# A change to a kernel

A Trainium2 kernel in raw Bass. Each change is traced through the code before it is run; then its result is given, and at the end why.

## The inputs

From the reference program:

~~~python
D_MODEL = 1024
BATCH = 1
SEQ = 512
DEPTH = 1
D_CONV = D_MODEL
CONV_WIDTH = 3
HEAD_DIM = 64
N_HEADS = D_MODEL // HEAD_DIM
N_KV_HEADS = N_HEADS // 8
GROUP = N_HEADS // N_KV_HEADS
WINDOW = 128
BLOCK = 128
N_BUCKETS = 32
MAX_DISTANCE = 128
D_FF = 4 * D_MODEL
EPS = 1e-6
NEG_INF = -1e30
Q_COLS = N_HEADS * HEAD_DIM
KV_COLS = N_KV_HEADS * HEAD_DIM
IN_COLS = 3 * D_CONV + Q_COLS + 2 * KV_COLS + 2 * D_MODEL
SPLITS = (D_CONV, 2 * D_CONV, 3 * D_CONV,
          3 * D_CONV + Q_COLS,
          3 * D_CONV + Q_COLS + KV_COLS,
          3 * D_CONV + Q_COLS + 2 * KV_COLS,
          3 * D_CONV + Q_COLS + 2 * KV_COLS + D_MODEL)
kernel_name = "hybrid_conv_swa_gated_block"
_drawn_inputs = setup_inputs
def setup_inputs(seed: int = 0) -> dict:
    key = jax.random.key(seed)
    ks = jax.random.split(key, 14)
    f32 = jnp.float32
    nrm = lambda k, shape, scale: jax.random.normal(k, shape, f32) * scale
    return {
        "x": nrm(ks[0], (BATCH, SEQ, D_MODEL), 1.0),
        "attn_norm_g": 1.0 + nrm(ks[1], (DEPTH, D_MODEL), 0.05),
        "w_in": nrm(ks[2], (DEPTH, D_MODEL, IN_COLS), D_MODEL ** -0.5),
        "conv_w": nrm(ks[3], (DEPTH, CONV_WIDTH, D_CONV), CONV_WIDTH ** -0.5),
        "w_conv_out": nrm(ks[4], (DEPTH, D_CONV, D_MODEL), D_CONV ** -0.5),
        "attn_sinks": nrm(ks[5], (DEPTH, N_HEADS), 0.5),
        "rel_bias": nrm(ks[6], (N_BUCKETS, N_HEADS), 0.5),
        "w_attn_out": nrm(ks[7], (DEPTH, Q_COLS, D_MODEL), Q_COLS ** -0.5),
        "w_o": nrm(ks[8], (DEPTH, D_MODEL, D_MODEL), D_MODEL ** -0.5),
        "mlp_norm_g": 1.0 + nrm(ks[9], (DEPTH, D_MODEL), 0.05),
        "w_up": nrm(ks[10], (DEPTH, D_MODEL, D_FF), D_MODEL ** -0.5),
        "w_down": nrm(ks[11], (DEPTH, D_FF, D_MODEL), D_FF ** -0.5),
        "final_norm_g": 1.0 + nrm(ks[12], (D_MODEL,), 0.05),
    }
def setup_inputs(seed=0):
    import zlib
    import numpy as np
    out = dict(_drawn_inputs(seed))
    spreads = {}
    factors = {'attn_sinks': 8.0}
    for name, (base, spread) in spreads.items():
        noise = np.random.default_rng([zlib.crc32(name.encode()), seed]).standard_normal(out[name].shape)
        drawn = base * np.exp(spread * noise) if base else spread * noise
        out[name] = __import__('jax').numpy.asarray(drawn.astype(out[name].dtype))
    for name, factor in factors.items():
        out[name] = (out[name] * factor).astype(out[name].dtype)
    return out
~~~

## The kernel

This version passes the check below. Parts that the changes do not touch are left out, as marked.

~~~python
from contextlib import ExitStack
import numpy as np
import concourse.bass as bass
from concourse import mybir
F32 = mybir.dt.float32
F32R = mybir.dt.float32r
ALU = mybir.AluOpType
ACT = mybir.ActivationFunctionType
P = 128
D = 1024
T = 512
KT = D // P
TB = T // P
HEADS, KV, HD = 16, 2, 64
# ... lines 15 to 18 left out
SCALE = HD ** -0.5
COL_B, COL_C, COL_X, COL_Q = 0, D, 2 * D, 3 * D
COL_KV = 4 * D
# ... lines 22 to 34 stand in the diff
    ratio = np.log(np.maximum(n, exact).astype(np.float32) / exact) / np.log(MAX_DIST / exact)
# ... lines 36 to 56 stand in the diff
    return s > WO and s % 2 == 1
# ... lines 58 to 74 left out
    before = [m for m in range(n) if slots[m] == slots[n]]
# ... lines 76 to 97 left out
def frees(engine, half, t):
    return sum(FREES[KINDS[x]][half] == engine for x in range(t + 1))
class Pass:
    def __init__(self, reg, first, end):
        self.reg, self.first, self.end = reg, first, end
def at(f, x, step, it):
    if isinstance(it, int):
        return f(x + step * it)
    v = [f(x + step * i) for i in range(it.first, it.end)]
    slope = v[1] - v[0]
    assert all(b - a == slope for a, b in zip(v, v[1:]))
    return it.reg * slope + (v[0] - slope * it.first)
def keys_of(n):
    return ((1,), P) if isinstance(n, int) and n == 0 else ((0, 1), 0)
def index(it):
    return it if isinstance(it, int) else it.reg
def first_of(it):
    return it if isinstance(it, int) else it.first
def build(nc, x, attn_norm_g, w_in, conv_w, w_conv_out, attn_sinks, rel_bias, w_attn_out, w_o,
          mlp_norm_g, w_up, w_down, final_norm_g, out):
    ctx = ExitStack()
    with ctx:
        base = -(-nc.sbuf_base // 64) * 64
        top = [base]
        def place(name, shape, dt=F32, offset=None):
            size = 4 * int(np.prod(shape[1:]))
            if offset is None:
                offset = top[0]
                top[0] = -(-(offset + size) // 64) * 64
            return nc.alloc_sbuf_tensor_at(name, shape, dt, offset=offset)
        ring_at = top[0]
        raw = [place(f"raw{i}", [P, 1024]) for i in range(4)]
        wgt = [place(f"wgt{i}", [P, 2, 2048], F32R) for i in range(3)]
# ... lines 131 to 134 left out
        qa = place("qa", [P, KT, T])
        y = place("y", [P, KT, T])
        one_at = top[0]
        bias = place("bias", [P, HEADS, 2 * P])
        qs = place("qs", [P, KT, 2, P], F32R)
        khi = place("khi", [P, KV, T], F32R)
        vnat = place("vnat", [P, TB, KV * HD])
        xn = place("xn", [P, TB, D], offset=one_at)
# ... lines 143 to 146 left out
        two_at = top[0]
        klo = place("klo", [P, KV, T], F32R)
# ... lines 149 to 161 left out
        ty_at = top[0]
        ty = place("ty", [P, 2, T])
        rbc = place("rbc", [P, TB, P], offset=ty_at + 4 * T)
        zc11, zc12, zc22 = (place(n, [P, 4, 2 * P], offset=o) for n, o in
# ... lines 166 to 172 stand in the diff
        home_at = [ring[7], ring[3], ring[1], ring[6], one[2], one[3], ring[4],
                   ring[1], qa_at + BUF, qa_at, ring[2], ring[7], ring[6], two[3], qa_at + 2 * BUF]
        high_at = [ring[5], ring[0]]
# ... lines 176 to 181 left out
        h2_sum = [place(f"h2_sum{i}", [P, 4, 2 * P], offset=o + BUF // 2) for i, o in enumerate(h2_at)]
        h2_a11, h2_a12, h2_a21, h2_a22 = (place(n, [P, 4, 2 * P], offset=o) for n, o in (
            ("h2_a11", h2_at[M5]), ("h2_a12", h2_at[M3]), ("h2_a21", h2_at[M7]), ("h2_a22", h2_at[N4] + BUF // 2)))
# ... lines 185 to 192 stand in the diff
        rbt = place("rbt", [HEADS, BUCKETS])
# ... lines 194 to 201 left out
        rms = place("rms", [P, 2, TB])
# ... lines 203 to 212 left out
        g1, g2 = 0, KT
        bias_rows = nc.dram_tensor("bias_rows", (HEADS, 3 * P), F32)
        h_sums = nc.dram_tensor("h_sums", (4, 2, P, 8 * P), F32)
        pair = [ctx.enter_context(nc.psum_tensor(f"pair{i}", [P, 2, T], F32)) for i in range(4)]
        bank = [pair[i // 2][:, i % 2, :] for i in range(8)]
        def region(s, i):
# ... lines 219 to 225 stand in the diff
        raw_in = [sem(f"raw_in{i}") for i in range(4)]
# ... lines 227 to 229 left out
        hi_ready, lo_ready = sem("hi_ready"), sem("lo_ready")
        half_ready = [sem(f"half_ready{j}") for j in range(2)]
        free_act = [sem(f"free_act{j}") for j in range(2)]
        free_dve = [sem(f"free_dve{j}") for j in range(2)]
        ident_step, zeroed, ext_step = sem("ident_step"), sem("zeroed"), sem("ext_step")
# ... lines 235 to 241 stand in the diff
                                                    ("qk_ready", "logits", "shift_ready", "exp_ready"))
# ... lines 243 to 248 left out
        hs_step, hs_split, hs_ready, hs_out = (sem(n) for n in ("hs_step", "hs_split", "hs_ready", "hs_out"))
# ... lines 250 to 276 left out
        def f32(ap):
            return ap.bitcast(F32)
        def cols(start, size):
            return bass.ds(start, size)
# ... lines 281 to 284 left out
        def weights(s, kh, nh):
            if s <= WO:
                w, row, col = (w_in, w_in, w_conv_out, w_attn_out, w_o)[s], 0, (COL_GC, COL_GA, 0, 0, 0)[s]
                kh = 1 - kh if s == WO else kh
            elif is_up(s):
                w, row, col = w_up, 0, D * ((s - WO) // 2)
            else:
                w, row, col = w_down, KT * ((s - WO) // 2 - 1), 0
            return w.rearrange("(k p) n -> p k n", p=P)[:, cols(row + 4 * kh, 4), col + 512 * nh:col + 512 * nh + 512]
# ... lines 294 to 299 stand in the diff
            return t[:, 4 * j:4 * j + 4, 2 * P * i:2 * P * i + 2 * P]
# ... lines 301 to 331 left out
        def four(r):
            return pair[r][:, :, :].rearrange("p a (b n) -> p (a b) n", b=2)
# ... lines 334 to 340 left out
        def _(sp):
            def load_chunk(c, step, it, src):
# ... lines 343 to 346 left out
                if backs[0] is not None:
                    wait_apart(sp, lo_ready, at(lambda v: v - min(backs) + 1, c, step, it))
                dst = raw[n][:, :].rearrange("p (k n) -> p k n", k=src.shape[1])
                sp.dma_start(dst, src).then_inc(raw_in[n], 16)
            def load_t(s, step, it, w, col):
# ... lines 352 to 375 stand in the diff
                sp.dma_start(home_rows(home_of(s, name)), weights(s, kh, nh)).then_inc(done, 16)
# ... lines 377 to 442 left out
        def _(pool):
            g = nc.gpsimd
            g.memset(ident[:, :], 0.0).then_inc(ident_step, 1)
# ... lines 446 to 449 left out
            pool.wait_ge(x_in[TB - 1], 16)
# ... lines 451 to 457 stand in the diff
            for b in range(BUCKETS):
                dist = np.flatnonzero(bucket == b)
                m0, n = 2 * P - 1 - int(dist[-1]), len(dist)
# ... lines 461 to 471 stand in the diff
                    g.affine_select(out=pt[:, part, 0, :], in_=pt[:, part, 1, :], compare_op=ALU.is_ge, fill=0.0, base=-P,
                                    pattern=[[0, 4], [1, P]], channel_multiplier=1).then_inc(pt_masked, 1)
            def add_t3(s):
                pool.wait_ge(b12_in, 16 * s) if s else pool.wait_ge(t3_base, 16)
                if s == GA:
                    pool.wait_ge(hs_in[HS.index(M7)], 32)
                pool.dma_start(home_rows(home_of(s, "T3")), weights(s, 1, 1), accum_op=ALU.add).then_inc(t3_in, 16)
# ... lines 479 to 514 left out
        def _(pe):
            mm = nc.tensor.matmul
            def transposed_strip(s, step, it, t, tstep, rhs, hooks={}):
                first = first_of(it)
                w = wgt[weight_slot(s + step * first)][:, :, :].rearrange("p c (k n) -> p c k n", k=KT)
                quarters = [(j, e) for j in range(2) for e in range(2)]
                for q, (j, e) in enumerate(quarters):
                    if e == 0 and t + tstep * first > 0:
                        who = FREES[KINDS[t - 1 + tstep * first]][j]
                        wait(pe, (free_act if who == "A" else free_dve)[j],
                             at(lambda v: frees(who, j, v), t - 1, tstep, it))
                    if j == 0:
                        wait(pe, lo_ready, at(lambda v: 2 * v + e + 1, s, step, it))
                    for k in range(4 * e, 4 * e + 4):
                        half = cols(j * P, P)
                        wh, wl = w[:, 0, k, half], w[:, 1, k, half]
                        mm(bank[j][:, :], wh, rhs[:, 0, k, :], start=(k == 0), stop=False)
                        mm(bank[j][:, :], wh, rhs[:, 1, k, :], start=False, stop=False)
                        last = mm(bank[j][:, :], wl, rhs[:, 0, k, :], start=False, stop=(k == KT - 1))
                    if e == 1:
                        last.then_inc(half_ready[j], 1)
                    for f in hooks.get(q, ()):
                        f()
# ... lines 538 to 559 left out
            def values(n, qd):
# ... lines 561 to 564 left out
                kg = qd // 2
                steps = [(kb, part) for kb in reversed(keys_of(n)[0]) for part in range(2)]
                for e, (kb, part) in enumerate(steps):
                    if e == 2:
                        wait(pe, pt_masked, 8 * n + (2 * qd - 6))
# ... lines 570 to 638 stand in the diff
# ... lines 639 to 643 left out
            def residual_transposes(i, j, r):
                for k in range(4):
                    for b in range(2):
                        last = nc.tensor.transpose(four(r)[:, k, b * P:(b + 1) * P],
# ... lines 648 to 824 left out
        def _(act):
# ... lines 826 to 831 left out
            def hi_chunks(s, step=0, it=0, chunks=(0, 1)):
                s1 = s + step * first_of(it)
                for e in chunks:
                    c, c1 = 2 * s + e, 2 * s1 + e
                    wait(act, raw_in[raw_slot(c1)], at(lambda v: 16 * raw_uses(v), c, 2 * step, it))
                    if e == 0:
                        slot_free(s - 2, step, it)
                    a(wgt[weight_slot(s1)][:, 0, 1024 * e:1024 * e + 1024], raw[raw_slot(c1)][:, :],
                      ACT.Copy).then_inc(hi_ready, 1)
            act.dma_start(prow[0:KT, :], attn_norm_g.rearrange("a (k p) -> (a k) p", p=P)).then_inc(rows_in, 16)
            act.dma_start(prow[KT:2 * KT, :], mlp_norm_g.rearrange("a (k p) -> (a k) p", p=P)).then_inc(rows_in, 16)
# ... lines 843 to 885 stand in the diff
                act.wait_ge(free_act[0], frees("A", 0, S_MIX - 1))
                for par in range(2):
                    half = slice(HD * par, HD * par + HD)
                    a(qs[half, :, par, ::-1], qa[half, :, cols(n * P, P)], ACT.Copy).then_inc(qs_hi, 1)
            def stage_values(n):
# ... lines 891 to 893 left out
                for kb in keys_of(n)[0]:
                    last = a(vs[:, kb, :, 0, :], block_values(n, kb), ACT.Copy)
# ... lines 896 to 909 left out
            def high_part(s, i):
# ... lines 911 to 918 left out
                elif n == 1:
                    act.wait_ge(lo_ready, 2 * S_OUT)
                else:
                    wait_used(act, *divmod(n - 2, 7))
                a(high[n % 2][:, :], home_raw[home_of(s, name)][:, :], ACT.Copy).then_inc(m_hi, 1)
            def mixer_block(n, it, before):
# ... lines 925 to 927 left out
                hi_chunks(S_MIX + 1, 3, it)
# ... lines 929 to 935 stand in the diff
                hi_chunks(S_MIX + 2, 3, it)
# ... lines 937 to 1232 left out
            act.dma_start(out[rows_of(3), 512:D], res[:, 3, 512:D]).then_inc(out_done, 16)
        @block.vector
        def _(dve):
            v = nc.vector
            def lo_chunks(s, step=0, it=0, chunks=(0, 1)):
                s1 = s + step * first_of(it)
                for e in chunks:
                    wait(dve, hi_ready, at(lambda w: 2 * w + e + 1, s, step, it))
# ... lines 1241 to 1328 stand in the diff
                    wait(dve, qs_hi, 2 * n + (par + 1))
                    v.tensor_tensor(qs[other, :, par, ::-1], qa[half, :, cols(n * P, P)], f32(qs[half, :, par, ::-1]),
                                    ALU.subtract).then_inc(qs_ready, 1)
# ... lines 1332 to 1365 left out
            def probs_lo(n, qd):
                wait(dve, pt_hi, 4 * n + (qd + 1))
                v.tensor_tensor(pt[:, 1, 1, :], bank[B_PT][:, :], f32(pt[:, 0, 1, :]), ALU.subtract).then_inc(pt_ready, 1)
            def attention_out(n, qd):
                wait_apart(dve, low_out, 4 * n + (qd + 1))
                for par in range(2):
                    hi, lo = (t[0:HD, 256 * par:256 * par + 256].rearrange("p (a n) -> p a n", a=2)[:, :, ::-1]
                              for t in (bank[B_PV], pv_low))
# ... lines 1374 to 1383 stand in the diff
                for i in (1, 0):
                    dve.wait_ge(conv1, n * 6 + (3 * j + 2 - i))
# ... lines 1386 to 1392 stand in the diff
            def sum_t2(s):
# ... lines 1394 to 1400 left out
                v.tensor_tensor(t2, b11, t3, ALU.add).then_inc(t_sum, 1)
# ... lines 1402 to 1825 left out
~~~

## The check

Each version is built for the chip and then run in the instruction-level simulator with its race detector on. The run must end, and the outputs must be finite and agree with the reference within bounds. A version can fail by a data race, a semaphore race, a deadlock, NaN or inf, wrong values, a read of memory that it has not written, or a refusal by the build. The simulator fills memory that was never written with NaN and refuses most reads of bytes that still belong to an earlier tile.

## Change 1, to the kernel above

~~~diff
--- before.py
+++ after.py
@@ -22,13 +22,15 @@
 COL_GC = COL_KV + 2 * KV * HD
 COL_GA = COL_GC + D
 SC = 256
-S_KV, S_Q = 0, 1
-S_MIX = S_Q + 4
+S_KV = 0
+S_MIX = 1
 S_OUT = S_MIX + 3 * 4
 STAGES = 13
 GC, GA, CO, AO, WO = range(5)
 M1, N2, M6, M5, M7, M3, N4 = range(7)
 MOVING = ("B11", "B21", "T2", "T1", "T3", "B22", "T4")
+H_SUMS = {M6: 0, M5: 1, M7: 2, M3: 3}
+LATE_TILES = (0, 1, 4, 5, 2, 3, 6, 7)
 def t5_bucket(dist):
     n = np.maximum(dist, 0)
     exact = BUCKETS // 2
@@ -36,21 +38,19 @@
     large = np.minimum(exact + (ratio * (BUCKETS - exact)).astype(np.int32), BUCKETS - 1)
     return np.where(n < exact, n, large)
 def weight_slot(s):
-    if s < S_MIX:
-        return 0 if s == S_KV else (1, 2)[(s - S_Q) % 2]
+    if s == S_KV:
+        return 0
     return (1, 0, 2)[(s - S_MIX) % 3]
 def raw_slot(c):
-    if c < 2 * S_Q:
+    if c < 2 * S_MIX:
         return 2 + c
-    if c < 2 * S_MIX:
-        return (c - 2 * S_Q) % 4
     return (c - 2 * S_MIX) % 3
 def raw_uses(c):
     return sum(raw_slot(x) == raw_slot(c) for x in range(c + 1))
 def raw_back(c):
     return next((d for d in range(1, c + 1) if raw_slot(c - d) == raw_slot(c)), None)
-KINDS = (["kv"] + ["q"] * 4 + ["c", "x", "b"] * 4)
-FREES = {"kv": "AD", "q": "AD", "c": "AA", "x": "DD", "b": "DD"}
+KINDS = (["kv"] + ["c", "x", "b"] * 4)
+FREES = {"kv": "AD", "c": "AA", "x": "DD", "b": "DD"}
 def unit(s, i):
     return 7 * s + i
 def is_up(s):
@@ -166,7 +166,6 @@
                             (("zc11", ta_at), ("zc12", tz_at), ("zc22", ty_at)))
         m2_sum, m1_sum = (place(n, [P, 4, 2 * P], offset=o) for n, o in (("m2_sum", ta_at), ("m1_sum", tz_at)))
         gfin = place("gfin", [P, D], offset=ty_at)
-        diag = place("diag", [P, P], offset=ty_at)
         BUF = 4 * 2048
         ring = [ring_at + BUF * i for i in range(8)]
         one, two = ([o + BUF * i for i in range(4)] for o in (one_at, two_at))
@@ -185,8 +184,16 @@
         hs_at = [qa_at + 2 * BUF, qa_at + 3 * BUF, two[3], two_at + 4 * KV * T + 4 * 8 * 2 * P]
         hs_hi = [place(f"hs_hi{i}", [P, 4, 2 * P], F32R, offset=o) for i, o in enumerate(hs_at)]
         hs_lo = [place(f"hs_lo{i}", [P, 4, 2 * P], F32R, offset=o + BUF // 2) for i, o in enumerate(hs_at)]
-        hs_sum = [place(f"hs_sum{i}", [P, 4, 2 * P], offset=o + BUF // 2) for i, o in enumerate(hs_at)]
+        hs_sum = [place(f"hs_sum{i}", [P, 4, 2 * P], offset=two[2] + BUF // 2 if i == 1 else o + BUF // 2)
+                  for i, o in enumerate(hs_at)]
         hs_part = place("hs_part", [P, 4, 2 * P], offset=hs_at[0])
+        pr_at = two_at + 4 * KV * T
+        q_at = {M1: ring[4], N2: ring[5], M6: pr_at, M5: one_at + BUF, M7: one[2], M3: ring[1], N4: pr_at}
+        ql_at = {**q_at, M1: ring[0], N2: one_at, M6: ring[0]}
+        q_raw = {i: place(f"q_raw{i}", [P, 2048], offset=o) for i, o in q_at.items() if i != N4}
+        q_raw[N4] = q_raw[M6]
+        q_lo = {i: place(f"q_lo{i}", [P, 2048], F32R, offset=o) for i, o in ql_at.items()}
+        q_hi = [place(f"q_hi{i}", [P, 2048], F32R, offset=ring[6 + i]) for i in range(2)]
         g_hi, g_lo = (place(n, [P, 4, 2 * P], F32R, offset=one[3] + o) for n, o in (("g_hi", 0), ("g_lo", BUF // 2)))
         ident = place("ident", [P, P])
         pcol = place("pcol", [P, 5 * KT])
@@ -219,7 +226,9 @@
             chain, n2 = ((0, 1), (3, 0), (1, 3), (0, 1))[s] if s < WO else (0, 1) if is_up(s) else (1, 3)
             other = 3 if s == WO else 2
             return {N2: 2 if s == WO else n2, M5: other, M3: other}.get(i, chain)
-        B_SC, B_PT, B_PV, B_VT = 2, 4, 6, 7
+        B_SC, B_PT, B_PV, B_VT = 2, 4, 6, 3
+        B_KV, B_TILE = 2, 2
+        Q_REGION = {N2: 0, M5: 2, M3: 2}
         def sem(name):
             return ctx.enter_context(nc.semaphore(name))
         x_in = [sem(f"x_in{b}") for b in range(TB)]
@@ -235,7 +244,14 @@
         par_t, par_ready = sem("par_t"), sem("par_ready")
         sq_done, rms_step, xn_ready, xt_ready = sem("sq_done"), sem("rms_step"), sem("xn_ready"), sem("xt_ready")
         h_hi, h_ready = sem("h_hi"), sem("h_ready")
-        first_hi, first_lo = sem("first_hi"), sem("first_lo")
+        wide = sem("wide")
+        q_b11, q_b21 = ([sem(f"{n}{e}") for e in range(2)] for n in ("q_b11_", "q_b21_"))
+        q_b22 = sem("q_b22")
+        q_t1_base, q_t1_in, q_t3_base, q_t3_in, q_t4_in, q_t2 = (
+            sem(n) for n in ("q_t1_base", "q_t1_in", "q_t3_base", "q_t3_in", "q_t4_in", "q_t2"))
+        q_high, q_low, q_prod = sem("q_high"), sem("q_low"), sem("q_prod")
+        q_c11, q_c12, q_c22, q_c21 = (sem(n) for n in ("q_c11", "q_c12", "q_c22", "q_c21"))
+        q_c11_base, q_c12_base, q_c22_base = (sem(n) for n in ("q_c11_base", "q_c12_base", "q_c22_base"))
         k_hi, vt_done, v_ready, conv1 = sem("k_hi"), sem("vt_done"), sem("v_ready"), sem("conv1")
         qs_hi, qs_ready, vs_hi, vs_ready = sem("qs_hi"), sem("qs_ready"), sem("vs_hi"), sem("vs_ready")
         qk_ready, logits, shift_ready, exp_ready = (sem(n) for n in
@@ -294,6 +310,7 @@
         def home_rows(home):
             return home_raw[home][:, :].rearrange("p (k n) -> p k n", k=4)
         HS = (M7, M6, M5, M3)
+        Q_ORDER = (M1, N2, M6, M5, M7, M3, N4)
         def corner(i, j):
             return res[:, 2 * i:2 * i + 2, 512 * j:512 * j + 512]
         def four_of(t, i, j):
@@ -352,24 +369,43 @@
                 v = w.rearrange("(k p) n -> p k n", p=P)
                 for a in range(2):
                     load_chunk(2 * s + a, 2 * step, it, v[:, 4 * a:4 * a + 4, cols(col, SC)])
-            for b in range(TB):
+            def q_weights(kh, nh, k0, n):
+                return w_in.rearrange("(k p) n -> p k n", p=P)[:, cols(4 * kh + k0, n), cols(COL_Q + 512 * nh, 512)]
+            def load_x(b):
                 sp.dma_start(xn[:, b, :], x[b * P:(b + 1) * P, :]).then_inc(x_in[b], 16)
+            def load_q_half(i, kh, e, done):
+                sp.dma_start(q_raw[i][:, 1024 * e:1024 * e + 1024].rearrange("p (k n) -> p k n", k=2),
+                             q_weights(kh, 0, 2 * e, 2)).then_inc(done, 16)
+            def load_q(i, kh, nh, done):
+                sp.dma_start(q_raw[i][:, :].rearrange("p (k n) -> p k n", k=4), q_weights(kh, nh, 0, 4)).then_inc(done, 16)
+            load_x(0)
+            load_x(1)
+            load_q_half(M1, 0, 0, q_b11[0])
+            load_q_half(M1, 0, 1, q_b11[1])
+            load_x(2)
+            load_x(3)
+            load_q_half(N2, 1, 0, q_b21[0])
+            load_q_half(N2, 1, 1, q_b21[1])
+            load_q(M7, 0, 1, q_t3_base)
             load_t(S_KV, 0, 0, w_in, COL_KV)
-            load_t(S_Q, 0, 0, w_in, COL_Q)
-            for i in range(1, 3):
-                load_t(S_Q + i, 0, 0, w_in, COL_Q + SC * i)
+            sp.wait_ge(xt_ready, 8)
+            load_q(M5, 0, 0, q_t1_base)
+            sp.wait_ge(lo_ready, 2)
+            load_q(M3, 1, 1, q_b22)
             sp.wait_ge(ext_step, 1 + BUCKETS)
             sp.dma_start(bias_rows[:, :], ext[:, :]).then_inc(bias_out, 16)
             sp.wait_ge(bias_out, 16)
-            sp.wait_ge(xt_ready, KT)
+            sp.wait_ge(q_prod, 6)
+            load_t(S_MIX, 3, 0, w_in, COL_C)
+            sp.wait_ge(q_prod, 8)
             band = bass.AP(bias_rows, 0, [[1, P], [3 * P, HEADS], [1, 2 * P]])
             sp.dma_start(bias[:, :, :], band).then_inc(bias_in, 16)
-            load_t(S_Q + 3, 0, 0, w_in, COL_Q + SC * 3)
-            with sp.Fori(0, 4) as n:
-                it = Pass(n, 0, 4)
-                load_t(S_MIX, 3, it, w_in, n * SC + COL_C)
-                load_t(S_MIX + 1, 3, it, w_in, n * SC + COL_X)
-                load_t(S_MIX + 2, 3, it, w_in, n * SC + COL_B)
+            sp.wait_ge(q_prod, 12)
+            for n in range(4):
+                if n:
+                    load_t(S_MIX, 3, n, w_in, n * SC + COL_C)
+                load_t(S_MIX + 1, 3, n, w_in, n * SC + COL_X)
+                load_t(S_MIX + 2, 3, n, w_in, n * SC + COL_B)
             def load_block(s, kh, nh):
                 name = f"B{kh + 1}{nh + 1}"
                 done = {"B11": b11_in, "B22": b22_in, "B12": b12_in, "B21": b21_in}[name]
@@ -451,7 +487,13 @@
             with nc.allow_non_contiguous_dma("a table of 32 x 16"):
                 pool.dma_start(rbt[:, :], rel_bias.rearrange("b h -> h b")).then_inc(table_in, 16)
             pool.dma_start(sink[:, :], bass.AP(attn_sinks.tensor, 0, [[0, P], [1, HEADS]])).then_inc(table_in, 16)
+            def add_q(i, kh, nh, done):
+                pool.dma_start(q_raw[i][:, :].rearrange("p (k n) -> p k n", k=4),
+                               w_in.rearrange("(k p) n -> p k n", p=P)[:, cols(4 * kh, 4), cols(COL_Q + 512 * nh, 512)],
+                               accum_op=ALU.add).then_inc(done, 16)
             g.memset(ext[:, :], NEG).then_inc(ext_step, 1)
+            pool.wait_ge(q_t3_base, 16)
+            add_q(M7, 1, 1, q_t3_in)
             pool.wait_ge(table_in, 16 * 2)
             pool.wait_ge(ext_step, 1)
             bucket = t5_bucket(np.arange(WINDOW))
@@ -461,11 +503,20 @@
                 g.tensor_copy(ext[:, m0:m0 + n], rbt[:, b:b + 1].to_broadcast([HEADS, n])).then_inc(ext_step, 1)
             for t in (tz[:, :, 0:2],):
                 g.memset(t, 0.0).then_inc(zeroed, 1)
-            for k in range(4):
-                pool.wait_ge(hs_ready, k + 1)
+            pool.wait_ge(q_t1_base, 16)
+            add_q(M5, 0, 1, q_t1_in)
+            def store_sum(i):
+                pool.wait_ge(hs_ready, H_SUMS[i] + 1)
+                k = HS.index(i)
                 for part, t in enumerate((hs_hi[k], hs_lo[k])):
                     pool.dma_start(h_sums[k, part, :, :], f32(t[:, :, :]).rearrange("p k n -> p (k n)")
                                    ).then_inc(hs_out, 16)
+            store_sum(M6)
+            pool.wait_ge(q_low, 5)
+            add_q(N4, 1, 0, q_t4_in)
+            store_sum(M5)
+            store_sum(M7)
+            store_sum(M3)
             def mask(n, qd):
                 for part, done in enumerate((pt_hi, pt_ready)):
                     pool.wait_ge(done, 4 * n + qd + 1)
@@ -570,69 +621,120 @@
                     last = mm(bank[B_PV][:, :], vs[:, kb, kg, :, :].rearrange("p a d -> p (a d)"), pt[:, part, kb, :],
                               start=(e == 0), stop=(e == len(steps) - 1))
                 last.then_inc(pv_ready, 1)
-            def x_transpose(b, k):
-                return nc.tensor.transpose(bank[k][:, b * P:(b + 1) * P], xn[:, b, k * P:(k + 1) * P], ident[:, :])
+            def tile_place(k):
+                return bank[B_TILE + k % 4][:, 2 * P * (k // 4):2 * P * (k // 4) + 2 * P]
+            def x_transposes(b):
+                pe.wait_ge(xn_ready, b + 1)
+                for n in range(4):
+                    for k in (n, n + 4):
+                        last = nc.tensor.transpose(tile_place(k)[:, P * (b % 2):P * (b % 2) + P],
+                                                   xn[:, b, k * P:(k + 1) * P], ident[:, :])
+                    if b % 2:
+                        last.then_inc(xt_ready, 1)
             def idle_transposes(n):
                 for _ in range(n):
                     nc.tensor.transpose(bank[KT - 2][:, 3 * P:T], ident[:, :], ident[:, :])
             pe.wait_ge(ident_step, 3)
             idle_transposes(28)
-            for b in range(2):
-                pe.wait_ge(xn_ready, b + 1)
-                for k in range(KT):
-                    x_transpose(b, k)
-                if b == 0:
-                    idle_transposes(4)
+            x_transposes(0)
             pe.wait_ge(rows_in, 16 * 3)
             nc.tensor.transpose(bank[KT - 1][:, T - 5 * KT:T], prow[:, :], ident[0:5 * KT, 0:5 * KT]).then_inc(par_t, 1)
-            idle_transposes(2)
-            pe.wait_ge(xn_ready, 3)
-            for k in range(KT):
-                if k == KT - 1:
-                    pe.wait_ge(par_ready, 1)
-                x_transpose(2, k)
-            pe.wait_ge(xn_ready, 4)
-            for k in range(KT):
-                mm(bank[k][:, T - P:T], xn[:, 3, k * P:(k + 1) * P], diag[:, :], start=True, stop=True).then_inc(xt_ready, 1)
-            def first_strip():
+            x_transposes(1)
+            idle_transposes(4)
+            def q_product(i, between={}):
+                at_ = Q_ORDER.index(i)
+                whi, wlo = (t[:, :].rearrange("p (k n) -> p k n", k=4) for t in (q_hi[at_ % 2], q_lo[i]))
+                if i in HS:
+                    ahi, alo = hs_hi[HS.index(i)][:, :, :], hs_lo[HS.index(i)][:, :, :]
+                else:
+                    ahi, alo = (four_of(h[:, part, :, :], *{M1: (0, 0), N2: (0, 1), N4: (1, 1)}[i]) for part in range(2))
+                acc = four(Q_REGION.get(i, 3))
+                for kind in range(3):
+                    w, a_ = ((whi, ahi), (whi, alo), (wlo, ahi))[kind]
+                    early_ = i in (M1, N2)
+                    if early_:
+                        order = [(k, f) for e in range(2) for k in (2 * e, 2 * e + 1) for f in range(4)] if kind < 2 else \
+                            [(k, f) for f in range(4) for k in range(4)]
+                    else:
+                        order = [(k, f) for f in range(4) for k in range(4)]
+                        if kind == 0:
+                            pe.wait_ge(q_high, at_ + 3)
+                        elif kind == 2:
+                            pe.wait_ge(q_low, at_ + 3)
+                        if i in HS:
+                            if kind < 2:
+                                pe.wait_ge((hs_split, hs_ready)[kind], H_SUMS[i] + 1)
+                    seen = 0
+                    for k, f in order:
+                        if early_ and k + 1 > seen:
+                            seen = k + 1
+                            if kind == 0:
+                                pe.wait_ge(h_hi, 4 * at_ + k + 1)
+                                if k % 2 == 0:
+                                    pe.wait_ge(q_high, 2 * at_ + k // 2 + 1)
+                            elif kind == 1:
+                                pe.wait_ge(h_ready, 4 * at_ + k + 1)
+                            elif k % 2 == 0:
+                                pe.wait_ge(q_low, 2 * at_ + k // 2 + 1)
+                        last = mm(acc[:, f, :], w[:, k, f * P:(f + 1) * P], a_[:, k, :],
+                                  start=(i in (M1, N2, M5) and kind == 0 and k == 0 and f % 2 == 0),
+                                  stop=(kind == 2 and k == 3), skip_group_check=True)
+                        if kind == 2 and k == 3 and f % 2 == 1:
+                            last.then_inc(q_prod, 1)
+                    if kind in between:
+                        between[kind]()
+            def late_transposes():
+                pe.wait_ge(h_ready, 8)
+                x_transposes(2)
+                x_transposes(3)
+            def kv_strip():
                 w = wgt[weight_slot(S_KV)][:, :, :].rearrange("p c (k n) -> p c k n", k=KT)
-                for k, j in [(k, j) for k in range(4) for j in range(2)] + [(k, j) for j in range(2) for k in range(4, KT)]:
-                    if j == 0 and k == 0:
-                        pe.wait_ge(first_lo, 1)
-                    elif j == 0 and k in (2, 4):
-                        pe.wait_ge(lo_ready, k // 2)
-                    pe.wait_ge(h_ready, max(k, j) + 1)
-                    half = cols((1 - j) * P, P)
-                    wh, wl = w[:, 0, k, half], w[:, 1, k, half]
-                    mm(bank[j][:, :], wh, h[:, 0, k, :], start=(k == 0), stop=False)
-                    mm(bank[j][:, :], wh, h[:, 1, k, :], start=False, stop=False)
-                    last = mm(bank[j][:, :], wl, h[:, 0, k, :], start=False, stop=(k == KT - 1))
-                    if k == KT - 1:
-                        last.then_inc(half_ready[j], 1)
-            first_strip()
+                for j in range(2):
+                    for at_, k in enumerate(LATE_TILES):
+                        if j == 0:
+                            pe.wait_ge(lo_ready, k // 4 + 1)
+                            pe.wait_ge(h_ready, 8 + max(at_, 2) + 1)
+                        half = cols((1 - j) * P, P)
+                        wh, wl = w[:, 0, k, half], w[:, 1, k, half]
+                        first, end = at_ == 0, at_ == KT - 1
+                        acc = bank[B_KV + j][:, :]
+                        mm(acc, wh, h[:, 0, k, :], start=first, stop=False)
+                        mm(acc, wh, h[:, 1, k, :], start=False, stop=False)
+                        last = mm(acc, wl, h[:, 0, k, :], start=False, stop=end)
+                    last.then_inc(half_ready[j], 1)
+            q_product(M1)
+            q_product(N2, {1: late_transposes})
+            kv_strip()
+            pe.wait_ge(q_c11_base, 1)
             def value_transposes():
                 pe.wait_ge(free_act[0], 1)
+                pe.wait_ge(free_dve[1], 1)
                 for b in range(TB):
                     last = nc.tensor.transpose(bank[B_VT][:, b * P:(b + 1) * P], ty[:, 1, b * P:(b + 1) * P],
                                                ident[:, :])
                 last.then_inc(vt_done, 1)
-            with pe.Fori(0, 2) as i:
-                it = Pass(i, 0, 2)
-                transposed_strip(S_Q, 2, it, 1, 2, h)
-                transposed_strip(S_Q + 1, 2, it, 2, 2, h)
+            q_product(M6)
+            q_product(M5)
+            pe.wait_ge(q_c12_base, 1)
+            q_product(M7)
             value_transposes()
+            pe.wait_ge(q_c22_base, 1)
+            q_product(M3)
+            pe.wait_ge(q_c22, 1)
+            q_product(N4)
+            pe.wait_ge(q_c11, 1)
             def mixer_block(n, it, before):
                 def on(f, m, qd):
                     return lambda: f(m, qd)
                 prev = before is not None
-                transposed_strip(S_MIX, 3, it, 5, 3, h, hooks={
+                transposed_strip(S_MIX, 3, it, S_MIX, 3, h, hooks={
                     1: [on(values, before, 2)] if prev else [],
                     2: [on(scores, n, 0)] + ([on(transpose_probs, before, 3)] if prev else [])})
-                transposed_strip(S_MIX + 1, 3, it, 6, 3, h, hooks={
+                transposed_strip(S_MIX + 1, 3, it, S_MIX + 1, 3, h, hooks={
                     0: ([on(values, before, 3)] if prev else []) + [on(scores, n, 1)],
                     2: [on(transpose_probs, n, 0)],
                     3: [on(scores, n, 2)]})
-                transposed_strip(S_MIX + 2, 3, it, 7, 3, h, hooks={
+                transposed_strip(S_MIX + 2, 3, it, S_MIX + 2, 3, h, hooks={
                     0: [on(values, n, 0)],
                     1: [on(transpose_probs, n, 1)],
                     2: [on(scores, n, 3)],
@@ -843,43 +945,82 @@
             act.dma_start(prow[2 * KT:5 * KT, :], conv_w.rearrange("a t (k p) -> (a t k) p", p=P)).then_inc(rows_in, 16)
             act.wait_ge(ident_step, 2)
             a(rms[:, 0, 0:1], eps[:, :], ACT.Sqrt)
-            for b in range(TB):
+            def root(b):
                 act.wait_ge(x_in[b], 16)
                 a(ta[:, :, :].rearrange("p a n -> p (a n)"), xn[:, b, :], ACT.Square,
                   accum_out=ssq[:, b:b + 1]).then_inc(sq_done, 1)
                 act.wait_ge(sq_done, b + 1)
                 a(rms[:, 0, b:b + 1], ssq[:, b:b + 1], ACT.Sqrt, bias=eps[:, :], scale=1.0 / D).then_inc(root_done, 1)
-            def first_weights(at_):
-                c = cols(512 * at_, 512)
-                act.wait_ge(raw_in[raw_slot(0)], 16)
-                a(wgt[weight_slot(S_KV)][:, 0, c], raw[raw_slot(0)][:, c], ACT.Copy).then_inc((first_hi, hi_ready)[at_], 1)
-            first_weights(0)
+            def q_high_half(i, e):
+                act.wait_ge((q_b11 if i == M1 else q_b21)[e], 16)
+                c = cols(1024 * e, 1024)
+                a(q_hi[Q_ORDER.index(i) % 2][:, c], q_raw[i][:, c], ACT.Copy).then_inc(q_high, 1)
+            def q_high_part(i):
+                at_ = Q_ORDER.index(i)
+                act.wait_ge({M6: q_t2, M5: q_t1_in, M7: q_t3_in, M3: q_b22, N4: q_t4_in}[i], 1 if i == M6 else 16)
+                act.wait_ge(q_prod, 2 * (at_ - 2) + 2)
+                a(q_hi[at_ % 2][:, :], q_raw[i][:, :], ACT.Copy).then_inc(q_high, 1)
+            def tile_of(k):
+                return bank[B_TILE + k % 4][:, 2 * P * (k // 4):2 * P * (k // 4) + 2 * P]
+            def tile_high(half, at_, k):
+                act.wait_ge(xt_ready, 4 * half + k % 4 + 1)
+                gain_ = pcol[:, g1 + k:g1 + k + 1]
+                t = cols(2 * P * half, 2 * P)
+                a(h[:, 0, k, t], tile_of(k), ACT.Copy, scale=gain_).then_inc(h_hi if not half else wide, 1)
+                if half:
+                    a(qa[:, k, t], tile_of(k), ACT.Copy, scale=gain_).then_inc(h_hi, 1)
+            root(0)
+            root(1)
+            q_high_half(M1, 0)
+            q_high_half(M1, 1)
             act.wait_ge(par_ready, 1)
-            for k in range(KT):
-                if k == 2:
-                    first_weights(1)
-                if k == KT // 2:
-                    hi_chunks(S_KV, chunks=(1,))
-                act.wait_ge(xt_ready, k + 1)
-                a(h[:, 0, k, :], bank[k][:, :], ACT.Copy, scale=pcol[:, g1 + k:g1 + k + 1]).then_inc(h_hi, 1)
-            hi_chunks(S_Q)
+            for k in range(4):
+                tile_high(0, k, k)
+            root(2)
+            for k in range(4, 8):
+                act.wait_ge(h_ready, k - 3)
+                tile_high(0, k, k)
+            q_high_half(N2, 0)
+            q_high_half(N2, 1)
+            root(3)
+            hi_chunks(S_KV)
+            for at_, k in enumerate(LATE_TILES):
+                if k // 4:
+                    act.wait_ge(h_ready, 8 + LATE_TILES.index(k - 4) + 1)
+                tile_high(1, at_, k)
+            def sum_high(i):
+                act.wait_ge(hs_step, {M7: 2, M6: 3, M5: 5, M3: 7}[i])
+                k = HS.index(i)
+                a(hs_hi[k][:, :, :], hs_sum[k][:, :, :], ACT.Copy).then_inc(hs_split, 1)
+            def q_copy(i, j, of, done, scale=1.0):
+                act.wait_ge(q_prod, 2 * Q_ORDER.index(of) + 2)
+                if i:
+                    act.wait_ge(hs_step, 3)
+                a(four_of(qa, i, j), four(Q_REGION.get(of, 3))[:, :, :], ACT.Copy, scale=scale).then_inc(done, 1)
+            q_copy(0, 0, M1, q_c11_base)
+            sum_high(M6)
+            q_high_part(M6)
             act.wait_ge(half_ready[0], 1)
-            a(ty[:, 1, :], bank[0][:, :], ACT.Copy).then_inc(free_act[0], 1)
+            a(ty[:, 1, :], bank[B_KV][:, :], ACT.Copy).then_inc(free_act[0], 1)
             act.wait_ge(half_ready[1], 1)
             for kg in range(KV):
                 for up in range(2):
-                    a(khi[HD * up:HD * up + HD, kg, :], bank[1][HD * kg:HD * kg + HD, :], ACT.Copy,
+                    a(khi[HD * up:HD * up + HD, kg, :], bank[B_KV + 1][HD * kg:HD * kg + HD, :], ACT.Copy,
                       scale=SCALE).then_inc(k_hi, 1)
-            def sum_high(k):
-                act.wait_ge(hs_step, (3, 5, 7, 9)[k])
-                a(hs_hi[k][:, :, :], hs_sum[k][:, :, :], ACT.Copy).then_inc(hs_split, 1)
-            for m in range(4):
-                hi_chunks(S_Q + 1 + m)
-                if m:
-                    sum_high(m - 1)
-                act.wait_ge(half_ready[0], 2 + m)
-                a(qa[:, 2 * m, :], bank[0][:, :], ACT.Copy).then_inc(free_act[0], 1)
-            sum_high(3)
+            sum_high(M5)
+            q_high_part(M5)
+            q_copy(0, 1, M6, q_c12_base, -1.0)
+            sum_high(M7)
+            q_high_part(M7)
+            q_copy(1, 1, M5, q_c22_base)
+            sum_high(M3)
+            q_high_part(M3)
+            q_high_part(N4)
+            hi_chunks(S_MIX)
+            q_copy(1, 0, N4, q_c21)
+            act.wait_ge(q_c11, 1)
+            act.wait_ge(q_c12, 1)
+            act.wait_ge(q_c22, 1)
             def stage_queries(n):
                 wait(act, qk_ready, 4 * n)
                 act.wait_ge(free_dve[1], frees("D", 1, S_MIX - 1))
@@ -929,7 +1070,7 @@
                 if before is not None:
                     lo_share(before, 2)
                 for j in range(2):
-                    act.wait_ge(half_ready[j], at(lambda v: v + 1, 5, 3, it))
+                    act.wait_ge(half_ready[j], at(lambda v: v + 1, S_MIX, 3, it))
                     a(ta[:, j, :], bank[j][:, :], ACT.Copy).then_inc(free_act[j], 1)
                     if j == 0 and before is not None:
                         probs_hi(before, 3)
@@ -1241,88 +1382,107 @@
                     w = wgt[weight_slot(s1)]
                     v.tensor_tensor(w[:, 1, 1024 * e:1024 * e + 1024], raw[raw_slot(2 * s1 + e)][:, :],
                                     f32(w[:, 0, 1024 * e:1024 * e + 1024]), ALU.subtract).then_inc(lo_ready, 1)
-            for b in range(TB):
+            def scale_x(b):
                 dve.wait_ge(root_done, b + 1)
                 v.reciprocal(rms[:, 1, b:b + 1], rms[:, 0, b:b + 1]).then_inc(rms_step, 1)
                 dve.wait_ge(rms_step, b + 1)
-                dst, src = (xn[:, b, :], xn[:, b, :]) if b < TB - 1 else (diag[:, :], ident[:, :])
-                v.tensor_scalar(dst, src, rms[:, 1, b:b + 1], None, ALU.mult).then_inc(xn_ready, 1)
-                if b == 2:
-                    dve.wait_ge(par_t, 1)
-                    v.tensor_copy(pcol[:, :], bank[KT - 1][:, T - 5 * KT:T]).then_inc(par_ready, 1)
-            def first_weights(at_):
-                dve.wait_ge((first_hi, hi_ready)[at_], 1)
-                c, w = cols(512 * at_, 512), wgt[weight_slot(S_KV)]
-                v.tensor_tensor(w[:, 1, c], raw[raw_slot(0)][:, c], f32(w[:, 0, c]), ALU.subtract
-                                ).then_inc((first_lo, lo_ready)[at_], 1)
-            first_weights(0)
-            for k in range(KT):
-                if k == 2:
-                    first_weights(1)
-                if k == KT // 2:
-                    lo_chunks(S_KV, chunks=(1,))
-                dve.wait_ge(h_hi, k + 1)
-                v.scalar_tensor_tensor(out=h[:, 1, k, :], in0=bank[k][:, :], scalar=pcol[:, g1 + k:g1 + k + 1],
-                                       in1=f32(h[:, 0, k, :]), op0=ALU.mult, op1=ALU.subtract).then_inc(h_ready, 1)
-            lo_chunks(S_Q)
-            for kg in range(KV):
-                src = slice(HD * kg, HD * kg + HD)
-                dve.wait_ge(k_hi, 2 * kg + 2)
-                for up in range(2):
-                    i = v.scalar_tensor_tensor(out=klo[HD * up:HD * up + HD, kg, :], in0=bank[1][src, :],
-                                               scalar=SCALE, in1=f32(khi[src, kg, :]), op0=ALU.mult,
-                                               op1=ALU.subtract)
-            i.then_inc(free_dve[1], 1)
+                v.tensor_scalar(xn[:, b, :], xn[:, b, :], rms[:, 1, b:b + 1], None, ALU.mult).then_inc(xn_ready, 1)
+            def q_low_half(i, e):
+                at_, c = Q_ORDER.index(i), cols(1024 * e, 1024)
+                dve.wait_ge(q_high, 2 * at_ + e + 1)
+                v.tensor_tensor(q_lo[i][:, c], q_raw[i][:, c], f32(q_hi[at_ % 2][:, c]), ALU.subtract).then_inc(q_low, 1)
+            def q_low_part(i):
+                at_ = Q_ORDER.index(i)
+                dve.wait_ge(q_high, at_ + 3)
+                if i == M6:
+                    dve.wait_ge(q_prod, 2)
+                v.tensor_tensor(q_lo[i][:, :], q_raw[i][:, :], f32(q_hi[at_ % 2][:, :]), ALU.subtract).then_inc(q_low, 1)
+            def tile_low(half, at_, k):
+                dve.wait_ge(h_hi, 8 * half + at_ + 1)
+                t = cols(2 * P * half, 2 * P)
+                src = bank[B_TILE + k % 4][:, 2 * P * (k // 4):2 * P * (k // 4) + 2 * P]
+                v.scalar_tensor_tensor(out=h[:, 1, k, t], in0=src, scalar=pcol[:, g1 + k:g1 + k + 1],
+                                       in1=f32(h[:, 0, k, t]), op0=ALU.mult, op1=ALU.subtract).then_inc(h_ready, 1)
+            scale_x(0)
+            scale_x(1)
+            dve.wait_ge(par_t, 1)
+            v.tensor_copy(pcol[:, :], bank[KT - 1][:, T - 5 * KT:T]).then_inc(par_ready, 1)
+            q_low_half(M1, 0)
+            for k in range(4):
+                tile_low(0, k, k)
+            q_low_half(M1, 1)
+            scale_x(2)
+            for k in range(4, 8):
+                tile_low(0, k, k)
+            q_low_half(N2, 0)
+            q_low_half(N2, 1)
+            scale_x(3)
+            lo_chunks(S_KV)
+            for at_, k in enumerate(LATE_TILES):
+                tile_low(1, at_, k)
             def h_part(part, i, j):
                 return f32(four_of(h[:, part, :, :], i, j))
             def step_done(n):
                 dve.wait_ge(hs_step, n)
             def h_s3():
-                v.tensor_tensor(hs_part[:, :, :], h_part(0, 0, 0), h_part(0, 1, 0), ALU.subtract).then_inc(hs_step, 1)
-                v.tensor_tensor(hs_sum[0][:, :, :], h_part(1, 0, 0), h_part(1, 1, 0), ALU.subtract).then_inc(hs_step, 1)
+                v.tensor_tensor(hs_part[:, :, :], h_part(0, 0, 0), four_of(qa, 1, 0), ALU.subtract).then_inc(hs_step, 1)
+                step_done(1)
+                v.tensor_tensor(hs_sum[0][:, :, :], hs_part[:, :, :], h_part(1, 0, 0), ALU.add).then_inc(hs_step, 1)
+            def h_s2():
                 step_done(2)
-                v.tensor_tensor(hs_sum[0][:, :, :], hs_part[:, :, :], hs_sum[0][:, :, :], ALU.add).then_inc(hs_step, 1)
-            def h_s2():
+                v.scalar_tensor_tensor(out=hs_sum[1][:, :, :], in0=four_of(qa, 1, 1), scalar=-1.0, in1=hs_sum[0][:, :, :],
+                                       op0=ALU.mult, op1=ALU.subtract).then_inc(hs_step, 1)
+            def h_s1():
                 step_done(3)
-                v.scalar_tensor_tensor(out=hs_sum[1][:, :, :], in0=h_part(0, 1, 1), scalar=-1.0, in1=hs_sum[0][:, :, :],
-                                       op0=ALU.mult, op1=ALU.subtract).then_inc(hs_step, 1)
+                v.tensor_tensor(hs_sum[2][:, :, :], h_part(0, 0, 0), hs_sum[1][:, :, :], ALU.add).then_inc(hs_step, 1)
                 step_done(4)
-                v.tensor_tensor(hs_sum[1][:, :, :], hs_sum[1][:, :, :], h_part(1, 1, 1), ALU.subtract).then_inc(hs_step, 1)
-            def h_s1():
-                step_done(5)
-                v.tensor_tensor(hs_sum[2][:, :, :], h_part(0, 0, 0), hs_sum[1][:, :, :], ALU.add).then_inc(hs_step, 1)
-                step_done(6)
                 v.tensor_tensor(hs_sum[2][:, :, :], hs_sum[2][:, :, :], h_part(1, 0, 0), ALU.add).then_inc(hs_step, 1)
             def h_s4():
-                step_done(5)
+                step_done(3)
                 v.tensor_tensor(hs_sum[3][:, :, :], h_part(0, 0, 1), hs_sum[1][:, :, :], ALU.add).then_inc(hs_step, 1)
-                step_done(8)
+                step_done(6)
                 v.tensor_tensor(hs_sum[3][:, :, :], hs_sum[3][:, :, :], h_part(1, 0, 1), ALU.add).then_inc(hs_step, 1)
-            def sum_low(k):
-                dve.wait_ge(hs_split, k + 1)
+            def sum_low(i):
+                dve.wait_ge(hs_split, H_SUMS[i] + 1)
+                k = HS.index(i)
                 v.tensor_tensor(hs_lo[k][:, :, :], hs_sum[k][:, :, :], f32(hs_hi[k][:, :, :]), ALU.subtract
                                 ).then_inc(hs_ready, 1)
-            def query_tile(m):
-                dve.wait_ge(half_ready[1], 2 + m)
-                v.tensor_copy(qa[:, 2 * m + 1, :], bank[1][:, :]).then_inc(free_dve[1], 1)
-            lo_chunks(S_Q + 1)
+            def q_sum_t2():
+                dve.wait_ge(q_t3_in, 16)
+                v.tensor_tensor(q_raw[M6][:, :], q_raw[M1][:, :], q_raw[M7][:, :], ALU.add).then_inc(q_t2, 1)
+            def q_add(i, j, of, base, done, op):
+                dve.wait_ge(base, 1)
+                dve.wait_ge(q_prod, 2 * Q_ORDER.index(of) + 2)
+                c = four_of(qa, i, j)
+                v.tensor_tensor(c, c, four(Q_REGION.get(of, 3)), op).then_inc(done, 1)
             h_s3()
-            query_tile(0)
-            lo_chunks(S_Q + 2)
             h_s2()
-            query_tile(1)
-            lo_chunks(S_Q + 3)
+            q_sum_t2()
+            sum_low(M6)
             h_s1()
+            q_low_part(M6)
+            sum_low(M5)
+            for kg in range(KV):
+                src = slice(HD * kg, HD * kg + HD)
+                dve.wait_ge(k_hi, 2 * kg + 2)
+                for up in range(2):
+                    i = v.scalar_tensor_tensor(out=klo[HD * up:HD * up + HD, kg, :], in0=bank[B_KV + 1][src, :],
+                                               scalar=SCALE, in1=f32(khi[src, kg, :]), op0=ALU.mult,
+                                               op1=ALU.subtract)
+            i.then_inc(free_dve[1], 1)
+            q_low_part(M5)
+            sum_low(M7)
             h_s4()
-            sum_low(0)
-            query_tile(2)
-            lo_chunks(S_Q + 4)
-            sum_low(1)
-            sum_low(2)
-            query_tile(3)
-            sum_low(3)
+            q_low_part(M7)
+            sum_low(M3)
+            q_add(0, 0, N2, q_c11_base, q_c11, ALU.add)
+            q_low_part(M3)
+            q_add(1, 1, M7, q_c22_base, q_c22, ALU.subtract)
             dve.wait_ge(vt_done, 1)
             v.tensor_copy(vnat[:, :, :], bank[B_VT][:, :].rearrange("p (b n) -> p b n", b=TB)).then_inc(v_ready, 1)
+            q_low_part(N4)
+            q_add(0, 1, M3, q_c12_base, q_c12, ALU.add)
+            lo_chunks(S_MIX)
             def stage_queries(n):
                 for par in range(2):
                     half, other = slice(HD * par, HD * par + HD), slice(HD - HD * par, 2 * HD - HD * par)
@@ -1374,10 +1534,10 @@
                     i = v.tensor_tensor(qa[HD * par:HD * par + HD, 2 * qd:2 * qd + 2, cols(n * P, P)], hi, lo, ALU.add)
                 i.then_inc(pv_out, 1)
             def conv(n, it, j):
-                dve.wait_ge(half_ready[j], at(lambda w: w + 1, 6, 3, it))
-                dve.wait_ge(free_act[j], at(lambda w: frees("A", j, w), 5, 3, it))
+                dve.wait_ge(half_ready[j], at(lambda w: w + 1, S_MIX + 1, 3, it))
+                dve.wait_ge(free_act[j], at(lambda w: frees("A", j, w), S_MIX, 3, it))
                 v.tensor_tensor(tz[:, j, 2:T + 2], bank[j][:, :], ta[:, j, :], ALU.mult).then_inc(free_dve[j], 1)
-                dve.wait_ge(free_dve[j], at(lambda w: frees("D", j, w), 6, 3, it))
+                dve.wait_ge(free_dve[j], at(lambda w: frees("D", j, w), S_MIX + 1, 3, it))
                 def tap(i):
                     return pcol[:, cols(n * 2 + (j + (2 + i) * KT), 1)]
                 v.tensor_scalar(ty[:, j, :], tz[:, j, 2:T + 2], tap(2), None, ALU.mult).then_inc(conv1, 1)
@@ -1386,7 +1546,7 @@
                     v.scalar_tensor_tensor(out=ty[:, j, :], in0=tz[:, j, i:T + i], scalar=tap(i), in1=ty[:, j, :],
                                            op0=ALU.mult, op1=ALU.add).then_inc(conv1, 1)
             def conv_gate(n, it, j):
-                dve.wait_ge(half_ready[j], at(lambda w: w + 1, 7, 3, it))
+                dve.wait_ge(half_ready[j], at(lambda w: w + 1, S_MIX + 2, 3, it))
                 wait(dve, conv1, n * 6 + (3 * j + 3))
                 v.tensor_tensor(y[:, cols(n * 2 + j, 1), :], bank[j][:, :].rearrange("p (a n) -> p a n", a=1),
                                 ty[:, j:j + 1, :], ALU.mult).then_inc(free_dve[j], 1)
~~~

### Trace

1. Hunks in order.
- Constants: `S_Q` goes, `S_MIX = 1`, `S_OUT = 13`; `H_SUMS` and `LATE_TILES` are new.
- `weight_slot`, `raw_slot`, `KINDS`, `FREES` lose the q strips.
- `diag` is removed.
- `hs_sum[1]` moves to `two[2] + BUF // 2`; `q_raw`, `q_lo`, `q_hi` alias `ring`, `one_at`, `pr_at`.
- `B_VT` 7 to 3; `B_KV = B_TILE = 2`; `Q_REGION`.
- New semaphores `wide` and `q_*`; `Q_ORDER`.
- SP: x and q loads, new waits, `Fori` unrolled.
- Pool: `add_q` accumulating DMAs, `store_sum`.
- PE: `x_transposes`, `q_product`, `kv_strip`.
- ACT and DVE: split copies, sums, `q_copy`, `q_add`; strip numbers become `S_MIX + i`.

2. Addresses, with `BUF` = 8192. `raw0..3` take 4096 bytes each, so ring[0] = raw0+raw1 and ring[1] = raw2+raw3. Each `wgt` takes 16384: wgt0 = ring[2..3], wgt1 = ring[4..5], wgt2 = ring[6..7]. So `q_raw[M1]`, `q_raw[N2]` fill wgt1, `q_hi` fills wgt2, `q_lo[M1]`, `q_lo[M6]` fill raw0+raw1, and `q_raw[M3]` fills raw2+raw3. `xn` blocks 0,1 lie at one[0], blocks 2,3 at one[1]; `bias` covers both. one[2] is `qs`, one[3] is `khi`. All new names are aliases, so no space grows.

3. PSUM. `four(r)` is banks 2r and 2r+1. M1, M6, M7, N4 use banks 6,7; N2 uses 0,1; M5, M3 use 4,5. Tiles use banks 2 to 5, the kv strip banks 2,3. `start` is set at f = 0 and f = 2, once per bank. The Trainium skill, PSUM — Partial Sum Buffer, says the first start clears the bits of the whole bank and a later group on other columns overwrites, so f = 1 and f = 3 begin correctly. M6, M7, N4 add onto M1 and M3 onto M5; no start lands in banks 6,7 between M1 and N4, nor in banks 4,5 between M5 and M3.

4. Does M1 collide with the `pcol` copy out of bank 7? M1 waits `h_hi >= 1`; ACT gives it after `act.wait_ge(par_ready, 1)`, which the copy increments. The idle transposes into bank 6 are earlier PE work. Closed.

5. Tiles, first half. `x_transposes(1)` gives `xt_ready` 1..4, one per bank after both k = n and n+4. ACT reads bank 2+k and raises `h_hi` k+1; DVE reads after `h_hi >= k+1`. ACT returns to the bank for k+4 only after `h_ready >= k - 3`, that is 1..4. `late_transposes` waits `h_ready >= 8` before overwriting.

6. Second half against `kv_strip`. `LATE_TILES` gives `h_ready` 9..16 for k = 0,1,4,5,2,3,6,7. Bank 2 holds k = 0,4; its last read is `h_ready` 11, and the first matmul waits `8 + max(0, 2) + 1` = 11. Bank 3 (k = 1,5, value 12) is written at j = 1, after value 16. ACT's return waits for k = 4,5,6,7 are 9,10,13,14, the DVE reads of k = 0,1,2,3. `h_hi` rides the second of two ACT reads; the first carries `wide`. DVE's wait on `h_hi` follows both on that FIFO queue.

7. Counts. `q_prod`: M1 2, N2 4, M6 6, M5 8, M7 10, M3 12, N4 14. `q_high` and `q_low`: halves 1..4, then M6 5 up to N4 9, equal to `at_ + 3`. `hs_step`: `h_s3` 1,2; `h_s2` 3; `h_s1` 4,5; `h_s4` 6,7, matching {M7: 2, M6: 3, M5: 5, M3: 7}. `hs_split` and `hs_ready` rise in the order M6, M5, M7, M3 on both engines, as `H_SUMS` states.

8. `qa` aliases. `four_of(qa, i, j)` is rows 4j..4j+3, columns 256i... `hs_hi[0]`/`hs_part` at `qa_at + 2*BUF` lies past the 16384 bytes of `qa`, in `y`. `h_s3` reads `qa(1,0)` after DVE's `h_hi >= 16`, which the `qa` copies increment. `q_copy` with i = 1 waits `hs_step >= 3`. `h_part(1,0,0)` was written by DVE with `h_ready` 1..4; later DVE waits on `h_hi` 5..8 follow ACT's waits on those values, so the chain exists.

9. SBUF reuse, one question each.
- `q_lo[N2]` over `xn` 0,1: its `q_high >= 3` follows ACT's `xt_ready >= 4`.
- `q_raw[M5]` over `xn` 2,3: `sp.wait_ge(xt_ready, 8)`; `root(3)` precedes it through `scale_x(3)`.
- `q_raw[M3]` over raw2/3: `lo_ready >= 2`.
- `q_lo[M6]` over `q_lo[M1]`: `dve.wait_ge(q_prod, 2)`.
- `q_hi` reuse: `q_prod >= 2*(at_-2)+2`, which also follows that product's `q_low`.
- `add_q(N4)` onto `q_raw[M6]`: `q_low >= 5` covers ACT's and DVE's reads.
- `bias`: `q_prod >= 8` covers N2 and M5.
- `q_sum_t2` reading `q_raw[M1]`: DVE's `q_high` waits follow `q_b11`.

10. Mixer loads. Chunks 2,3 have slots 0,1, `raw_back` None, `raw_uses` 1; `q_prod >= 6` frees `q_lo[M6]`. Chunk 4 has slot 2, `raw_uses` 2, and follows `q_prod >= 12`, freeing `q_lo[M3]`. Chunk 5 needs `lo_ready` for chunk 2, given by DVE's `lo_chunks(S_MIX)`. `hi_chunks(S_MIX)` writes wgt1 part 0, ring[4]; its last reader `q_sum_t2` is behind `q_t2`. The low part over `q_raw[N2]` follows ACT's `q_prod >= 10`. Stage 3 writes wgt2 over `q_hi` after `q_copy(1, 0, N4)` waited `q_prod >= 14`. `slot_free(-1)` is left out.

11. Later PSUM handovers. M6 waits `q_c11_base`. M5 overwrites banks 4,5 after `h_ready >= 16`. M7 waits `q_c12_base`, M3 `q_c22_base`, N4 `q_c22`. `value_transposes` into bank 3 waits `free_dve[1]`, which follows `k_hi`. The mixer on banks 0,1 waits `q_c11`. Bank 3 is read by the `vnat` copy and banks 4,5 by `q_add(0,1)`; scores need `qs_ready`, later on DVE, and `qs_hi` follows `q_c12`. Is the `vnat` read's completion visible to PE? ACT's `q_copy(N4)` needs `q_low >= 9`, a later DVE completion on a FIFO queue; `scores` is left out. `q_c21` has no printed wait; ACT's `stage_queries` reads `qa(1,0)` only from n = 2, after `qk_ready >= 8`, many ACT completions later.

12. Deadlock? DVE `sum_low(M5)` needs ACT past `half_ready[1]`, which `kv_strip` gives without later DVE work. ACT `q_copy(1,1,M5)` needs `q_low >= 6`, reached after `k_hi`. `q_add(1,1,M7)` needs `q_prod >= 10`, available. N4 needs `q_t4_in`: Pool needs `hs_ready >= 1`, `q_low >= 5`. `q_t1_in` needs `xt_ready >= 8`, early. `sp.wait_ge(ext_step, ...)` follows `q_t3_base`, already issued. No cycle appears. Each new DMA semaphore has one DMA.

13. Algebra, A token blocks, B weights. S3 = A11−A21, S2 = −A22−S3 = A21−A22−A11, `hs_sum[2]` = A21−A22, `hs_sum[3]` = A12+S2. T3 = B12+B22, T2 = B11+T3, T1 = B11+B12, T4 = T2+B21.
- C11 = A11B11 + A12B21, right.
- Chain = A11B11 + S2T2; C12 = −chain + (A21−A22)T1 + (A12+S2)B22. B11: −A11−S2+A21−A22 = 0. B12: −S2+A21−A22 = A11. B22: A12. Right.
- C22 = M5 − (chain + S3T3). B11: A21−A22−A11−S2 = 0. B12: A21−A22−S2−S3 = A21−A22+A22 = A21. B22: A22. Right.
- C21 = chain + S3T3 + A22T4. B11: A11+S2+A22 = A21. B12, B22: S2+S3+A22 = 0. B21: A22. Right.

14. Two placements rest on omitted lines. `pr_at` is `two_at + 4096`, `hs_sum[1]` starts at `two_at + 20480`, and `hs_hi[3]` spans 12288..20480; these do not overlap each other. The tensors beneath are left out. Accumulating DMAs are issued from Pool with float32 on both sides, legal per the Trainium skill, DMA: Bandwidth & Descriptors.

15. Weighing. No printed line gives a certain fault; counts, banks and algebra agree. The riskiest new access is `kv_strip` writing bank 2 while tiles are still read, closed by `pe.wait_ge(h_ready, 8 + max(at_, 2) + 1)`. The remaining exposure is a race among the many aliases: the unwaited `q_c21`, and the omitted tensors at `pr_at`. The forecast is a pass, with a data race the likeliest alternative.

Verdict before the run: it passes the check (chance of passing: 60 in 100).

### Result

The version passed the check. It also gave the right result on a Trainium2 chip.

## Why change 1 passed

A near version read memory that it had not written, or went out of bounds:

~~~text
RuntimeError: Attempt to read data for sbuf tensor q_raw6_169 (id: 126) accessed memory that's potentially conflicting with
  - q_raw2_165 (line 127, 
~~~

From that version to this one:

~~~diff
--- before.py
+++ after.py
@@ -191,5 +191,6 @@
         q_at = {M1: ring[4], N2: ring[5], M6: pr_at, M5: one_at + BUF, M7: one[2], M3: ring[1], N4: pr_at}
         ql_at = {**q_at, M1: ring[0], N2: one_at, M6: ring[0]}
-        q_raw = {i: place(f"q_raw{i}", [P, 2048], offset=o) for i, o in q_at.items()}
+        q_raw = {i: place(f"q_raw{i}", [P, 2048], offset=o) for i, o in q_at.items() if i != N4}
+        q_raw[N4] = q_raw[M6]
         q_lo = {i: place(f"q_lo{i}", [P, 2048], F32R, offset=o) for i, o in ql_at.items()}
         q_hi = [place(f"q_hi{i}", [P, 2048], F32R, offset=ring[6 + i]) for i in range(2)]
~~~

The most fragile place is the in-place build of T4 at `pr_at`. `q_sum_t2` writes B11 + T3 through `q_raw[M6]`. Later `add_q(N4, 1, 0, q_t4_in)` accumulates B21 onto the same bytes with `accum_op=ALU.add`. The Trainium skill, DMA: Bandwidth & Descriptors, says an accumulating DMA reads its destination before writing it.

The deciding rule comes from the check and the message: the simulator refuses most reads of bytes that still belong to another tensor. With `M1, N2, M6, M5, M7, M3, N4 = range(7)`, M6 is 2 and N4 is 6. In the near version `place(f"q_raw{i}", ...)` made `q_raw2` and `q_raw6` two tensors at one offset. Nothing writes `q_raw6` before the accumulate, so its first read met bytes owned by `q_raw2`, the pair the message names. The message names no instruction; the accumulating DMA is the likely reader.

`if i != N4` and `q_raw[N4] = q_raw[M6]` leave one tensor, so writer and reader share a name. The order is kept by `pool.wait_ge(q_low, 5)`: the fifth increment comes from `q_low_part(M6)`, which waits `q_high >= 5`, so both engines' reads of T2 are finished.

The two versions use the same offsets and waits, so the near version would likely compute the same on a chip (not run).

The trace in hindsight. One figure is false: step 14 says `hs_hi[3]` spans 12288..20480 from `two_at`, but a `[P, 4, 2 * P]` tensor takes 4096 bytes, so `hs_hi[3]` ends at 16384 and `hs_lo[3]` and `hs_sum[3]` share the rest up to 20480. The step's conclusion that these do not overlap `q_raw[M6]` or `hs_sum[1]` still holds. Step 15 rests the forecast on counts, banks and algebra (steps 3 to 7, 11 and 13); step 9 holds the line that bears on the near version, the accumulate "onto `q_raw[M6]`" behind `q_low >= 5`. The trace took that alias as given and did not ask under which name T2 is written; it ranked `kv_strip` on bank 2 as riskiest, while the near version broke on the name at `pr_at`.

Steps 8, 10, 11 and 14 rested partly on left-out lines: the tensors between `wgt` and `qa`, `slot_free(-1)`, `scores`, and the tensors beneath `pr_at`. The pass with the race detector settles the unwaited `q_c21` and the `pr_at` overlap for the check. The chip run shows a right result once, not order on every schedule.

To carry over. When a change accumulates in place onto a buffer placed by offset, check that the accumulating DMA's destination is the same tensor object that wrote those bytes, not a second name at the same offset. Check also that its wait covers every reader of the old value.
